# A change to a kernel

A Trainium2 kernel in Tile. Each change is traced through the code before it is run; then its result is given, and at the end why.

## The reference

~~~python
import numpy as np
def setup_inputs():
    batch, heads, seq, dim = 8, 8, 512, 64
    return {
        "q": np.random.randn(batch, heads, seq, dim).astype(np.float32),
        "k": np.random.randn(batch, heads, seq, dim).astype(np.float32),
    }
def reference(q: np.ndarray, k: np.ndarray) -> np.ndarray:
    scale = 1.0 / np.sqrt(q.shape[-1])
    return (np.einsum('bhqd,bhkd->bhqk', q, k) * scale).astype(np.float32)
import numpy as _np_drawn
_drawn = setup_inputs
def setup_inputs():
    _np_drawn.random.seed(56809997)
    return _drawn()
~~~

## The kernel

This version passes the check below.

~~~python
from contextlib import ExitStack
import concourse.bass as bass
import concourse.tile as tile
from concourse import bass_utils, mybir
from concourse._compat import with_exitstack
from concourse.masks import make_identity
@with_exitstack
def kernel_body(
    ctx: ExitStack,
    tc: tile.TileContext,
    q: bass.AP,
    k: bass.AP,
    out: bass.AP,
):
    nc = tc.nc
    B, H, S, D = q.shape
    scale = 1.0 / (D ** 0.5)
    P = 128
    UNITS = B // 2
    N = H
    M = P // (2 * H)
    R = S // M
    J = R // 2
    RO = 8
    U = S // RO
    JP = J // 2
    JJ = J // RO // 2
    W = 8
    IW = W // JJ
    TILES = N // 2
    f32 = mybir.dt.float32
    bf16 = mybir.dt.bfloat16
    q_r = q.rearrange("(v b) g (m j) d -> v (b g m) (j d)", b=2, j=R)
    k_r = k.rearrange("(v b) g (m j) d -> v (b g m) (j d)", b=2, j=R)
    out_r = out.rearrange("(v b) (t x h) (u i) k -> v (b t) (h u) x (i k)", b=2, x=2, h=2, i=RO)
    consts = ctx.enter_context(tc.tile_pool(name="consts", bufs=1))
    big_pool = ctx.enter_context(tc.tile_pool(name="big", bufs=3))
    bf_pool = ctx.enter_context(tc.tile_pool(name="bf", bufs=6))
    t_pool = ctx.enter_context(tc.tile_pool(name="t", bufs=2))
    tpsum_pool = ctx.enter_context(tc.tile_pool(name="tpsum", bufs=2, space=bass.MemoryType.PSUM))
    psum_pool = ctx.enter_context(tc.tile_pool(name="psum", bufs=2, space=bass.MemoryType.PSUM))
    pinned = tc.keep_in_program_order
    n_evac = 0
    n_tp = 0
    def evacuate(dst, src):
        nonlocal n_evac
        if n_evac % 2 == 0:
            pinned(nc.scalar.mul(out=dst, in_=src, mul=scale))
        else:
            pinned(nc.vector.tensor_scalar(out=dst, in0=src, scalar1=scale, scalar2=None,
                                           op0=mybir.AluOpType.mult))
        n_evac += 1
    def half(h):
        return slice(h * D, (h + 1) * D)
    def words(ap):
        return ap.bitcast(f32)
    def load_and_cast(v):
        xf = big_pool.tile([P, 2, 2, J * D], f32, name="big")
        both = []
        for x, src in enumerate((k_r, q_r)):
            nc.sync.dma_start(out=xf[:, x], in_=src[v].rearrange("p (s c) -> p s c", s=2))
        for x in range(2):
            xb = bf_pool.tile([P, JP, 2, D, 2], bf16, name="xb")
            wide = (1, RO)[x]
            for s in range(2):
                pinned(nc.gpsimd.tensor_copy(
                    out=xb[:, :, s].rearrange("p (g i) d e -> p g e i d", i=wide),
                    in_=xf[:, x, s].rearrange("p (g e i d) -> p g e i d", e=2, i=wide, d=D)))
            both.append(words(xb.rearrange("p j s d e -> p j (s d e)")))
        return both
    def rearrange(tp, pattern, dst):
        nonlocal n_tp
        copy = (nc.vector.tensor_copy, nc.scalar.copy)[n_tp % 2]
        n_tp += 1
        for s in range(2):
            src = tp[half(s)].rearrange(pattern, n=N, h=2)
            for h in range(2):
                pinned(copy(out=dst(s, h), in_=src[:, h]))
                yield
    def transpose(v, kb, qb):
        kT = t_pool.tile([P, N, M, 2, J], bf16, name="kT")
        qz = qzs[v % 2]
        ts[v] = (kT, qz)
        kw = words(kT)
        qw = words(qz)
        for j0 in range(0, JP, W):
            tp = tpsum_pool.tile([P, W, P], f32, name="tp")
            for j in range(W):
                pinned(nc.tensor.transpose(out=tp[:, j, :], identity=identity, in_=kb[:, j0 + j]))
            yield
            yield from rearrange(tp, "d j (n h m) -> d h n m j",
                                 lambda s, h: kw[half(h), :, :, s, j0:j0 + W])
        for i0 in range(0, RO, IW):
            tp = tpsum_pool.tile([P, IW, JJ, P], f32, name="tp")
            for i in range(IW):
                for jj in range(JJ):
                    pinned(nc.tensor.transpose(out=tp[:, i, jj, :], identity=identity,
                                               in_=qb[:, RO * jj + i0 + i]))
            yield
            yield from rearrange(tp, "d i jj (n h m) -> d h i n m jj",
                                 lambda s, h: qw[half(h), i0:i0 + IW, :, h * U // 2:(h + 1) * U // 2]
                                 .rearrange("d i n (m s jj) -> d s i n m jj", s=2, jj=JJ)[:, s])
    def scores(v, t):
        kT, qz = ts[v]
        o = big_pool.tile([P, 2, RO, S], f32, name="big")
        for x in range(2):
            n = 2 * t + x
            for i in range(0, RO, 2):
                ps = psum_pool.tile([P, 2, S], f32, name="ps")
                for w in range(2):
                    pinned(nc.tensor.matmul(out=ps[:, w, :], lhsT=qz[:, i + w, n, :],
                                            rhs=kT[:, n].rearrange("d m s j -> d (m s j)"),
                                            start=True, stop=True))
                evacuate(o[:, x, i:i + 2, :], ps)
                yield
        nc.sync.dma_start(out=out_r[v, t], in_=o.rearrange("p x i k -> p x (i k)"))
    def take(steps, count):
        for _ in range(count):
            next(steps, None)
    identity = consts.tile([P, P], dtype=f32)
    make_identity(nc, identity)
    qzs = [consts.tile([P, RO, N, P], bf16, name=f"qz{n}") for n in range(2)]
    for qz in qzs:
        nc.vector.memset(qz, 0.0)
    cast = [load_and_cast(v) for v in range(UNITS)]
    ts = {}
    for _ in transpose(0, *cast[0]):
        pass
    for v in range(UNITS):
        ahead = transpose(v + 1, *cast[v + 1]) if v + 1 < UNITS else iter(())
        for t in range(TILES):
            for n, _ in enumerate(scores(v, t)):
                take(ahead, 1 if v == 0 else int(n in (0, 2, 3, 5, 6)))
        for _ in ahead:
            pass
_INS = ['q', 'k']
_OUTS = [((8, 8, 512, 512), 'float32')]
def kernel(**inputs):
    import numpy as _np
    import concourse.bacc as _bacc
    import concourse.tile as _tile
    from concourse import mybir as _mybir
    from concourse.bass_utils import run_bass_kernel_spmd as _run
    nc = _bacc.Bacc("TRN2", target_bir_lowering=False, num_devices=1)
    arrays, args = {}, []
    for name in _INS:
        a = _np.ascontiguousarray(inputs[name])
        if a.dtype.kind in "iu":
            a = a.astype(_np.int64)
        arrays[f"in_{name}_dram"] = a
        args.append(nc.dram_tensor(f"in_{name}_dram", a.shape, _mybir.dt.from_np(a.dtype), kind="ExternalInput").ap())
    for i, (shape, dtype) in enumerate(_OUTS):
        dt = _mybir.dt.from_np(_np.dtype(dtype))
        args.append(nc.dram_tensor(f"out_{i}_dram", shape, dt, kind="ExternalOutput").ap())
    with _tile.TileContext(nc) as tc:
        kernel_body(tc, *args)
    r = _run(nc, [arrays], core_ids=[0])
    got = tuple(r.results[0][f"out_{i}_dram"] for i in range(len(_OUTS)))
    return got[0]
~~~

## The check

Each version is built for the chip and then run in the instruction-level simulator with its race detector on. The run must end, and the outputs must be finite and agree with the reference within bounds. A version can fail by a data race, a semaphore race, a deadlock, NaN or inf, wrong values, a read of memory that it has not written, or a refusal by the build. The simulator fills memory that was never written with NaN and refuses most reads of bytes that still belong to an earlier tile. Tile gives a tile its slot at its first write; tiles of one tag take their slots in the order in which the code first writes them, while other ready work may be reordered; a deadlock over slots is found when the kernel is built.

## Change 1, to the kernel above

~~~diff
--- before.py
+++ after.py
@@ -1,12 +1,7 @@
-from contextlib import ExitStack
 import concourse.bass as bass
 import concourse.tile as tile
 from concourse import bass_utils, mybir
-from concourse._compat import with_exitstack
-from concourse.masks import make_identity
-@with_exitstack
 def kernel_body(
-    ctx: ExitStack,
     tc: tile.TileContext,
     q: bass.AP,
     k: bass.AP,
@@ -28,111 +23,183 @@
     W = 8
     IW = W // JJ
     TILES = N // 2
+    CHUNKS = 4
+    SLOTS = 12
+    PAIRS = RO
     f32 = mybir.dt.float32
     bf16 = mybir.dt.bfloat16
+    mult = mybir.AluOpType.mult
+    names = ["ready", "room", "moved", "zeroed", "ident", "turn", "pe_act", "pe_dve",
+             "free0", "free1", "free2", "out_act", "out_dve", "staged"]
+    sem = {name: nc.alloc_semaphore(name) for name in names}
+    load_sems = [nc.alloc_semaphore(f"load{n}") for n in range(2 * UNITS)]
+    store_sems = [nc.alloc_semaphore(f"store{n}") for n in range(3)]
+    tc.close()
+    tc.compile()
     q_r = q.rearrange("(v b) g (m j) d -> v (b g m) (j d)", b=2, j=R)
     k_r = k.rearrange("(v b) g (m j) d -> v (b g m) (j d)", b=2, j=R)
-    out_r = out.rearrange("(v b) (t x h) (u i) k -> v (b t) (h u) x (i k)", b=2, x=2, h=2, i=RO)
-    consts = ctx.enter_context(tc.tile_pool(name="consts", bufs=1))
-    big_pool = ctx.enter_context(tc.tile_pool(name="big", bufs=3))
-    bf_pool = ctx.enter_context(tc.tile_pool(name="bf", bufs=6))
-    t_pool = ctx.enter_context(tc.tile_pool(name="t", bufs=2))
-    tpsum_pool = ctx.enter_context(tc.tile_pool(name="tpsum", bufs=2, space=bass.MemoryType.PSUM))
-    psum_pool = ctx.enter_context(tc.tile_pool(name="psum", bufs=2, space=bass.MemoryType.PSUM))
-    pinned = tc.keep_in_program_order
-    n_evac = 0
-    n_tp = 0
-    def evacuate(dst, src):
-        nonlocal n_evac
-        if n_evac % 2 == 0:
-            pinned(nc.scalar.mul(out=dst, in_=src, mul=scale))
-        else:
-            pinned(nc.vector.tensor_scalar(out=dst, in0=src, scalar1=scale, scalar2=None,
-                                           op0=mybir.AluOpType.mult))
-        n_evac += 1
+    out_r = out.rearrange("(v b) (t x h) (u i) k -> (v b t) (h u) x (i k)", b=2, x=2, h=2, i=RO)
+    bigs = [nc.alloc_sbuf_tensor(f"big{n}", [P, 2, RO, S], f32)[:] for n in range(3)]
+    xb = nc.alloc_sbuf_tensor("xb", [P, SLOTS * W, 2, D, 2], bf16)[:]
+    xs = nc.alloc_sbuf_tensor("xs", [P, W, 2, D, 2], bf16)[:]
+    kT = nc.alloc_sbuf_tensor("kT", [P, 2 * N, M, 2, J], bf16)[:]
+    qz = nc.alloc_sbuf_tensor("qz", [P, 2 * N, RO, P], bf16)[:]
+    identity = nc.alloc_sbuf_tensor("identity", [P, P], f32)[:]
+    tp = nc.alloc_psum_tensor("tp", [P, W, P], f32)[:]
+    pss = [nc.alloc_psum_tensor(f"ps{n}", [P, 2, S], f32)[:] for n in range(3)]
+    def words(ap):
+        return ap.bitcast(f32)
     def half(h):
         return slice(h * D, (h + 1) * D)
-    def words(ap):
-        return ap.bitcast(f32)
-    def load_and_cast(v):
-        xf = big_pool.tile([P, 2, 2, J * D], f32, name="big")
-        both = []
+    kw = words(kT)
+    qw = words(qz)
+    xw = words(xb.rearrange("p w s d e -> p w (s d e)"))
+    xsw = words(xs.rearrange("p w s d e -> p w (s d e)"))
+    keys = kT.rearrange("p n m s j -> p n (m s j)")
+    def xf(v):
+        return bigs[v % 3].rearrange("p x i k -> p (x i k)").rearrange(
+            "p (x s c) -> p x s c", x=2, s=2)
+    for v in range(UNITS):
+        if v == 3:
+            nc.sync.wait_ge(sem["staged"], 1)
         for x, src in enumerate((k_r, q_r)):
-            nc.sync.dma_start(out=xf[:, x], in_=src[v].rearrange("p (s c) -> p s c", s=2))
+            nc.sync.dma_start(out=xf(v)[:, x], in_=src[v].rearrange("p (s c) -> p s c", s=2)
+                              ).then_inc(load_sems[2 * v + x], 16)
+    def store_buffer(g):
+        return bigs[(g + 1) % 3]
+    for g in range(4 * UNITS):
+        nc.sync.wait_ge(sem["out_act"], g + 1)
+        nc.sync.wait_ge(sem["out_dve"], g + 1)
+        nc.sync.dma_start(out=out_r[g], in_=store_buffer(g).rearrange("p x i k -> p x (i k)")
+                          ).then_inc(store_sems[g % 3], 16)
+        if g >= 2 and g + 1 < 4 * UNITS:
+            nc.sync.wait_ge(store_sems[(g - 2) % 3], 16 * ((g - 2) // 3 + 1))
+            nc.sync.sem_inc(sem["room"], 1)
+    for n in range(3):
+        nc.sync.wait_ge(store_sems[n], 16 * len(range(n, 4 * UNITS, 3)))
+    nc.gpsimd.memset(identity, 0.0).then_inc(sem["ident"], 1)
+    nc.gpsimd.wait_ge(sem["ident"], 1)
+    nc.gpsimd.affine_select(out=identity, in_=identity, compare_op=mybir.AluOpType.not_equal,
+                            fill=1.0, base=0, pattern=[[-1, P]], channel_multiplier=1
+                            ).then_inc(sem["ident"], 1)
+    def fill(c):
+        if c > CHUNKS:
+            nc.gpsimd.wait_ge(sem["turn"], c)
+        w0 = c % SLOTS * W
+        nc.gpsimd.tensor_copy(out=xs.rearrange("p w s d e -> p (w s d e)"),
+                              in_=xb[:, w0:w0 + W].rearrange("p w s d e -> p (w s d e)")
+                              ).then_inc(sem["ready"], 1)
+    for v in range(UNITS):
         for x in range(2):
-            xb = bf_pool.tile([P, JP, 2, D, 2], bf16, name="xb")
-            wide = (1, RO)[x]
+            w0 = (v * CHUNKS + 2 * x) % SLOTS * W
+            nc.gpsimd.wait_ge(load_sems[2 * v + x], 16)
+            if v == 3:
+                nc.gpsimd.wait_ge(sem["turn"], CHUNKS)
             for s in range(2):
-                pinned(nc.gpsimd.tensor_copy(
-                    out=xb[:, :, s].rearrange("p (g i) d e -> p g e i d", i=wide),
-                    in_=xf[:, x, s].rearrange("p (g e i d) -> p g e i d", e=2, i=wide, d=D)))
-            both.append(words(xb.rearrange("p j s d e -> p j (s d e)")))
-        return both
-    def rearrange(tp, pattern, dst):
-        nonlocal n_tp
-        copy = (nc.vector.tensor_copy, nc.scalar.copy)[n_tp % 2]
-        n_tp += 1
-        for s in range(2):
-            src = tp[half(s)].rearrange(pattern, n=N, h=2)
-            for h in range(2):
-                pinned(copy(out=dst(s, h), in_=src[:, h]))
-                yield
-    def transpose(v, kb, qb):
-        kT = t_pool.tile([P, N, M, 2, J], bf16, name="kT")
-        qz = qzs[v % 2]
-        ts[v] = (kT, qz)
-        kw = words(kT)
-        qw = words(qz)
-        for j0 in range(0, JP, W):
-            tp = tpsum_pool.tile([P, W, P], f32, name="tp")
-            for j in range(W):
-                pinned(nc.tensor.transpose(out=tp[:, j, :], identity=identity, in_=kb[:, j0 + j]))
-            yield
-            yield from rearrange(tp, "d j (n h m) -> d h n m j",
-                                 lambda s, h: kw[half(h), :, :, s, j0:j0 + W])
-        for i0 in range(0, RO, IW):
-            tp = tpsum_pool.tile([P, IW, JJ, P], f32, name="tp")
-            for i in range(IW):
-                for jj in range(JJ):
-                    pinned(nc.tensor.transpose(out=tp[:, i, jj, :], identity=identity,
-                                               in_=qb[:, RO * jj + i0 + i]))
-            yield
-            yield from rearrange(tp, "d i jj (n h m) -> d h i n m jj",
-                                 lambda s, h: qw[half(h), i0:i0 + IW, :, h * U // 2:(h + 1) * U // 2]
-                                 .rearrange("d i n (m s jj) -> d s i n m jj", s=2, jj=JJ)[:, s])
-    def scores(v, t):
-        kT, qz = ts[v]
-        o = big_pool.tile([P, 2, RO, S], f32, name="big")
-        for x in range(2):
-            n = 2 * t + x
-            for i in range(0, RO, 2):
-                ps = psum_pool.tile([P, 2, S], f32, name="ps")
-                for w in range(2):
-                    pinned(nc.tensor.matmul(out=ps[:, w, :], lhsT=qz[:, i + w, n, :],
-                                            rhs=kT[:, n].rearrange("d m s j -> d (m s j)"),
-                                            start=True, stop=True))
-                evacuate(o[:, x, i:i + 2, :], ps)
-                yield
-        nc.sync.dma_start(out=out_r[v, t], in_=o.rearrange("p x i k -> p x (i k)"))
-    def take(steps, count):
-        for _ in range(count):
-            next(steps, None)
-    identity = consts.tile([P, P], dtype=f32)
-    make_identity(nc, identity)
-    qzs = [consts.tile([P, RO, N, P], bf16, name=f"qz{n}") for n in range(2)]
-    for qz in qzs:
-        nc.vector.memset(qz, 0.0)
-    cast = [load_and_cast(v) for v in range(UNITS)]
-    ts = {}
-    for _ in transpose(0, *cast[0]):
-        pass
-    for v in range(UNITS):
-        ahead = transpose(v + 1, *cast[v + 1]) if v + 1 < UNITS else iter(())
-        for t in range(TILES):
-            for n, _ in enumerate(scores(v, t)):
-                take(ahead, 1 if v == 0 else int(n in (0, 2, 3, 5, 6)))
-        for _ in ahead:
-            pass
+                src = xf(v)[:, x, s]
+                dst = xb[:, w0:w0 + JP, s]
+                if x == 0:
+                    src = src.rearrange("p (j e d) -> p j e d", e=2, d=D)
+                    dst = dst.rearrange("p j d e -> p j e d")
+                else:
+                    src = src.rearrange("p (j e i d) -> p j e i d", e=2, i=RO, d=D)
+                    dst = dst.rearrange("p (i j) d e -> p j e i d", i=RO)
+                cast = nc.gpsimd.tensor_copy(out=dst, in_=src)
+                if s == 1 and v == 0:
+                    cast.then_inc(sem["ready"], 2)
+        nc.gpsimd.drain().then_inc(sem["staged" if v == 0 else "room"], 1)
+        if v in (1, 2):
+            fill(CHUNKS + v - 1)
+    for c in range(CHUNKS + 2, CHUNKS * UNITS):
+        fill(c)
+    pe = nc.tensor
+    def turn(src, dst):
+        for w in range(W):
+            ins = pe.transpose(out=dst[:, w], identity=identity, in_=src[:, w])
+        ins.then_inc(sem["turn"], 1)
+    def take(name, count=1):
+        pe.wait_ge(sem[name], count).then_inc(sem[name], -count)
+    def scores(n2, p):
+        x, i = p // 4, p % 4 * 2
+        take(f"free{p % 3}")
+        ps = pss[p % 3]
+        for w in range(2):
+            ins = pe.matmul(out=ps[:, w, :],
+                            lhsT=qz[:, bass.ds(n2 + x, 1), i + w].rearrange("p n c -> p (n c)"),
+                            rhs=keys[:, bass.ds(n2 + x, 1)].rearrange("p n c -> p (n c)"),
+                            start=True, stop=True)
+        ins.then_inc(sem["pe_dve" if p % 2 else "pe_act"], 1)
+    pe.addr_align(bass.FETCH_BLOCK_INSTRUCTIONS, max_nops=0)
+    pe.wait_ge(sem["ident"], 2)
+    first = [tp] + [ps.rearrange("p w (c k) -> p (w c) k", k=P) for ps in pss]
+    for c in range(CHUNKS):
+        take("ready")
+        turn(xw[:, c * W:(c + 1) * W], first[c])
+    take("moved", 3 * CHUNKS)
+    for n in range(3):
+        pe.sem_inc(sem[f"free{n}"], 1)
+    with pe.Fori(0, CHUNKS * (UNITS - 1)) as g:
+        take("moved", CHUNKS)
+        take("room")
+        n2 = g % (2 * TILES) * 2
+        for p in range(3):
+            scores(n2, p)
+        take("ready")
+        turn(xsw, tp)
+        for p in range(3, PAIRS):
+            scores(n2, p)
+    take("moved", CHUNKS)
+    with pe.Fori(CHUNKS * (UNITS - 1), CHUNKS * UNITS) as g:
+        take("room")
+        n2 = g % (2 * TILES) * 2
+        for p in range(PAIRS):
+            scores(n2, p)
+    def move(copy, c, s, tile_):
+        v, t = divmod(c, CHUNKS)
+        n0 = v % 2 * N
+        h0 = t % 2 * W
+        if t < 2:
+            src = tile_[half(s)].rearrange("d j (n h m) -> d h n m j", n=N, h=2)
+        else:
+            src = tile_[half(s)].rearrange("d (i jj) (n h m) -> d h i n m jj", jj=JJ, n=N, h=2)
+            h0 = t % 2 * IW
+        for h in range(2):
+            if t < 2:
+                dst = kw[half(h), n0:n0 + N, :, s, h0:h0 + W]
+            else:
+                dst = qw[half(h), n0:n0 + N, h0:h0 + IW, h * U // 2:(h + 1) * U // 2].rearrange(
+                    "d n i (m s jj) -> d s i n m jj", s=2, jj=JJ)[:, s]
+            copy(out=dst, in_=src[:, h]).then_inc(sem["moved"], 1)
+    def evacuator(engine, copy, scaled, parity, done, drained):
+        engine.addr_align(bass.FETCH_BLOCK_INSTRUCTIONS // 2, max_nops=0)
+        if parity:
+            for v in range(2):
+                engine.memset(qz[:, v * N:(v + 1) * N], 0.0).then_inc(sem["zeroed"], 1)
+        for c in range(CHUNKS):
+            engine.wait_ge(sem["turn"], c + 1)
+            if c == 2:
+                engine.wait_ge(sem["zeroed"], 2)
+            move(copy, c, parity, first[c])
+        count = 0
+        for g in range(CHUNKS * UNITS):
+            o = store_buffer(g)
+            for p in range(parity, PAIRS, 2):
+                x, i = p // 4, p % 4 * 2
+                count += 1
+                engine.wait_ge(done, count)
+                scaled(o[:, x, i:i + 2, :], pss[p % 3]).then_inc(sem[f"free{p % 3}"], 1)
+                c = g + CHUNKS
+                if p in (1, 2) and c < CHUNKS * UNITS:
+                    engine.wait_ge(sem["turn"], c + 1)
+                    move(copy, c, parity, tp)
+            engine.drain().then_inc(drained, 1)
+    evacuator(nc.scalar, nc.scalar.copy,
+              lambda o, ps: nc.scalar.mul(out=o, in_=ps, mul=scale),
+              0, sem["pe_act"], sem["out_act"])
+    evacuator(nc.vector, nc.vector.tensor_copy,
+              lambda o, ps: nc.vector.tensor_scalar(out=o, in0=ps, scalar1=scale, scalar2=None,
+                                                    op0=mult),
+              1, sem["pe_dve"], sem["out_dve"])
 _INS = ['q', 'k']
 _OUTS = [((8, 8, 512, 512), 'float32')]
 def kernel(**inputs):
~~~

### Trace

1. Hunks in order.
   - Imports and the `ctx` parameter go.
   - Constants `CHUNKS=4`, `SLOTS=12` and `PAIRS=8` arrive, with 14 named semaphores, 8 load semaphores and 3 store semaphores. Then come `tc.close()` and `tc.compile()`.
   - Pools become fixed tensors: `bigs`, `xb`, `xs`, `kT`, `qz`, `identity`, PSUM `tp` and `pss`. `out_r` merges (v b t).
   - Each engine gets a hand-written stream: sync (loads, stores), gpsimd (identity, casts, `fill`), PE (unrolled transposes, two `Fori` loops), and ACT and DVE through `evacuator`.

2. Space. Bigs take 3×32768 = 98304 bytes, xb 96×512 = 49152, xs 4096, kT 16×1024 = 16384, qz 16×2048 = 32768 and identity 512. That is 201216 bytes, about 196.5 KiB, against the roughly 208 KiB usable that the Trainium skill's SBUF page gives. PSUM is four tensors of 4 KiB, exactly 8 banks, and each `ps[:, w, :]` is one bank.

3. Indices of casts and moves. Here M=8, R=64, J=32, JP=16, JJ=2, IW=4 and U=64.
   - The q cast writes word `(i j)` = 2i+jj, so 8 consecutive words are 4 values of i by 2 of jj. `move` splits them as `"d (i jj) (n h m) ..."`, which agrees.
   - A q row is 64m+32s+16jj+8e+i = 8(8m+4s+2jj+e)+i, and the qz column is h·64+8m+4s+2jj+e, as `(u i)` requires.
   - K words keep order j; the key index is 64m+32s+2j+e.
   - `n2 = g % 8 * 2` equals (v%2)·8+2t, matching `n0 = v % 2 * N`.
   - `(v b t)` merges: t steps 4 heads and b steps 8, so the strides agree.

4. Big buffers. Loads 0, 1 and 2 fill big0, big1 and big2. Load 3 reuses big0 after `wait_ge(sem["staged"], 1)`, raised by the drain behind unit 0's casts. Stores use `bigs[(g+1)%3]`: g=0 big1, g=1 big2, g=2 big0. The three gpsimd `room` increments follow the drains of v=1, 2 and 3, the last readers of those loads.
   For g=3 on big1, sync at g=2 waits `store_sems[0] >= 16`, which is store 0. At g=14 it waits store 12: index 0, 16·5, correct. `room` gets 3+13 = 16, and PE takes 12+4 = 16. Could sync's increment meet a wait meant for gpsimd's? Its first needs `out_act >= 3`, which needs PE's third take, so the two sources are ordered.
   Each store semaphore has one DMA in flight, since store g+1 follows the wait on store g-2.

5. Gpsimd. The identity memset and `affine_select` are separated by a wait on `ident`, and PE waits for 2. Unit 0's s=1 casts raise `ready` by 2 each, four in all, for PE's four takes. Does the s=1 completion cover s=0? The Trainium skill says each core starts instruction N+1 only after finishing its share of N, so all eight cores finishing s=1 implies s=0.
   `fill(4)` follows v=1's drain and reads words 32..39, where v=1 x=0 wrote. `fill(5)` waits turn 5. Unit 3's casts overwrite words 0..31 after turn≥4, when PE has read them. `fill(15)` reads words 24..31, from the v=3 q cast, drained. `xs` is rewritten for c only after `turn >= c`.

6. Deadlock over that order. Gpsimd stalls at `fill(5)` until PE transposes chunk 4 in g=0. That needs `room` 1 (v=1 drain) and `ready` (`fill(4)`), both earlier. PE g=1 needs room from v=2's drain, raised before `fill(5)`. PE g=2 needs room from v=3, whose load waits only on `staged`. No cycle.

7. PE against the evacuators.
   - `free0` serves p=0,3,6, `free1` p=1,4,7 and `free2` p=2,5. Each starts with one token from PE, and each evacuation returns one, so a single increment is outstanding per take.
   - `pe_act` and `pe_dve` rise 4 per g, and the `count` variables match.
   - DVE stops after p=1 and ACT after p=2 for turn c+1; PE transposes after p=2 without needing a later evacuation. Then p=3 needs `free0` from ACT's p=0, already given.

8. tp and banks. ACT moves s=0 (partitions 0..63) and DVE s=1 (64..127), both reading the same tp banks at once. The Trainium skill says different quadrants of one bank do not collide. PE rewrites tp in g only after `take("moved", CHUNKS)`.

9. The `moved` count. Each chunk gives 2 from ACT and 2 from DVE. The first four chunks give 16, and PE does `take("moved", 3 * CHUNKS)`, which is 12, while all 16 may be pending. Can different sets of increments meet the 12? Yes: 8 from ACT and 4 from DVE, or 6 and 6. What follows is only three `sem_inc` on `free`, and then the g=0 `take("moved", CHUNKS)` needs the other 4. So before any matmul writes a ps bank or reads kT, all 16 are complete. Later takes face exactly 4 pending: at g, chunk g+3's moves. The total is 12+48+4 = 64 = 16·4. Data order holds; a detector that objects to any ambiguous intermediate wait would object here.

10. kT and qz reuse. Chunk 8 is moved in g=4 over unit 0's half. Turn 9 follows the g=0..3 matmuls on PE, which complete in order. Zeros: DVE memsets both qz halves, and both engines wait `zeroed >= 2` at c=2, the first q chunk. The off-diagonal blocks stay zero.

11. Output side. ACT and DVE each drain before `out_act` and `out_dve`, so the store sees whole rows. The last waits, 96, 80 and 80, cover 6, 5 and 5 stores.

12. Operands. Transposes are fp32 into fp32 PSUM, matmuls read bf16 from SBUF, and gpsimd touches only SBUF. DVE takes one PSUM input. The behaviour of `tc.close()` followed by the `with` exit is not printed.

13. Weighing. No data fault, count mismatch or cycle was found. The riskiest new access is the first matmuls' overwrite of the ps banks the moves still read; the g=0 `take("moved", CHUNKS)` closes it after the 12. The residual risk is the two-engine wait at 12 being reported as a semaphore race, and the unseen builder calls. The forecast is a pass.

Verdict before the run: it passes the check (chance of passing: 66 in 100).

### Result

The version failed with a semaphore race.

~~~text
SemaphoreRace: DVE (I-780) increments semaphore 102:moved from 0 to 1 and is not ordered after PE (I-265)'s wait for it >= 12, which can be met by Activation (I-574) (incremented it to 3), Activation (I-575) (incremented it to 4), Activation (I-577) (incremented it to 7), Activation (I-578) (incremented it to 8), Activation (I-581) (incremented it to 9), Activation (I-582) (incremented it to 11) and also by Activation (I-574) (incremented it to 3), Activation (I-575) (incremented it to 4), Activation (I-577) (incremented it to 7), Activation (I-578) (incremented it to 8), Activation (I-581) (incremented it to 9) and this update: on hardware the wait may pass after either.
~~~

## Trying a fix

Step 9 found it. PE (I-265) is `take("moved", 3 * CHUNKS)`: it waits for 12 while Activation and DVE may supply 16, so DVE (I-780) may be among the 12 or outside them. The repair must wait for 16 yet leave 4 for g=0.

~~~diff
--- before.py
+++ after.py
@@ -136,5 +136,5 @@
         take("ready")
         turn(xw[:, c * W:(c + 1) * W], first[c])
-    take("moved", 3 * CHUNKS)
+    pe.wait_ge(sem["moved"], 4 * CHUNKS).then_inc(sem["moved"], -3 * CHUNKS)
     for n in range(3):
         pe.sem_inc(sem[f"free{n}"], 1)
~~~

The wait now counts all 16 increments of the first four chunks, so none is left unordered. Subtracting 12 leaves 4 for g=0, and chunk 4's moves need turn 5, which follows that take. The total stays 64, and the 16 depend only on the first turns and the zeroing, so no cycle arises. Loop takes face exactly 4. The remaining risk is a fault hidden behind this one, such as the shared tp banks. Chance of passing: 85 in 100.

The patched version passed the check.

The run confirms that a wait for all 16 removes the race and that no second fault stops the check; the patched version was not run on a chip. The patch removes the ambiguous wait that the check reports. It protects no data that was unprotected before, since the g=0 `take("moved", CHUNKS)` already held every matmul behind all 16 moves. It gives up only raising `free0` to `free2` before the last four moves, though no matmul ran that early. "must wait for 16" is too strong: a `moved` semaphore per engine, with waits for 6 and 6, would also leave nothing ambiguous.

## Why change 1 failed

An increment that a wait did not count is safe when it is ordered after the wait, or after the increments that the wait counted. ACT's and DVE's moves have no order between them, so those left over from a wait for 12 have neither. Before the change, Tile generated every semaphore. The g=0 `take("moved", CHUNKS)` still held the first matmul behind all the moves, so the code shows no wrong data. Chip behaviour was not run.

The trace in hindsight. Step 9 had the fault in hand. It asked "Can different sets of increments meet the 12?" and answered "Yes". It even noted that "a detector that objects to any ambiguous intermediate wait would object here", but did not conclude that the check's race detector does so. The check lists a semaphore race as a failure of its own, so that "Yes" was the failure even though "Data order holds" is right.

Step 13 went wrong by ranking it as "residual risk" and forecasting a pass. Balanced totals on `moved` do not settle which increments meet a wait.

Steps 4 and 7 applied the right test to `room` and the `free` semaphores, and the patched version passed with both untouched.

To carry over. When hand-written semaphores let two unordered engines raise one semaphore, compare each wait's threshold with all increments that can be pending. Any increment beyond the threshold that can meet the wait in place of a counted one, and that is ordered neither after the wait nor after the increments it counted, is a semaphore race under this check, even if a later wait protects the data.
